# A change to a kernel

A Trainium2 kernel in Tile. Each change is traced through the code before it is run; then its result is given, and at the end why.

## The inputs

From the reference program:

~~~python
D_MODEL = 1024
BATCH = 1
SEQ = 1024
DEPTH = 1
DEC_BATCH = 1
DEC_SEQ = 64
PAST_LEN = 512
CHUNK = 64
Q_BLOCK = 128
NORM_EPS = 1e-6
SSM_D_INNER = 2 * D_MODEL
SSM_HEAD_DIM = 64
SSM_HEADS = SSM_D_INNER // SSM_HEAD_DIM
SSM_GROUPS = 4
SSM_HEADS_PER_GROUP = SSM_HEADS // SSM_GROUPS
SSM_D_STATE = 128
SSM_CONV = 4
SSM_CONV_DIM = SSM_D_INNER + 2 * SSM_GROUPS * SSM_D_STATE
DT_MIN = 1e-3
DT_MAX = 1e-1
ATT_HEADS = 8
ATT_HEAD_DIM = 64
ATT_QK_WIDTH = 2 * ATT_HEADS * ATT_HEAD_DIM
ATT_V_WIDTH = ATT_HEADS * 2 * ATT_HEAD_DIM
ROPE_THETA = 500000.0
ROT_DIM = ATT_HEAD_DIM // 4
D_FF = 2816
FFN_CONV = 3
IN_SIZES = (SSM_D_INNER, SSM_CONV_DIM, SSM_HEADS, ATT_QK_WIDTH, ATT_QK_WIDTH, ATT_V_WIDTH, D_MODEL, D_MODEL)
IN_WIDTH = sum(IN_SIZES)
kernel_name = "hybrid_ssd_diffattn_convffn_stream_step"
~~~

The reference program's inputs, by name, type and shape:

~~~text
x_prompt: float32 [1, 1024, 1024]
x_sample: float32 [1, 64, 1024]
cache_k: float32 [1, 1, 512, 16, 64]
cache_v: float32 [1, 1, 512, 8, 128]
state_ssm: float32 [1, 1, 32, 64, 128]
state_ssm_conv: float32 [1, 1, 3, 3072]
state_ffn_conv: float32 [1, 1, 2, 2816]
norm_mix_w: float32 [1, 1024]
w_in: float32 [1, 1024, 10272]
ssm_conv_w: float32 [1, 4, 3072]
ssm_conv_b: float32 [1, 3072]
ssm_dt_bias: float32 [1, 32]
ssm_a_log: float32 [1, 32]
ssm_d: float32 [1, 32]
ssm_norm_w: float32 [1, 2048]
q_norm_w: float32 [1, 64]
k_norm_w: float32 [1, 64]
lambda_q1: float32 [1, 64]
lambda_k1: float32 [1, 64]
lambda_q2: float32 [1, 64]
lambda_k2: float32 [1, 64]
subln_w: float32 [1, 128]
w_branch_ssm: float32 [1, 2048, 1024]
w_branch_attn: float32 [1, 1024, 1024]
w_out: float32 [1, 1024, 1024]
norm_ffn_w: float32 [1, 1024]
w_up: float32 [1, 1024, 5632]
ffn_conv_w: float32 [1, 3, 2816]
ffn_conv_b: float32 [1, 2816]
w_down: float32 [1, 2816, 1024]
~~~

## The kernel

This version passes the check below. Parts that the changes do not touch are left out, as marked.

~~~python
import math
from itertools import chain
from contextlib import ExitStack
import concourse.bass as bass
import concourse.tile as tile
from concourse import mybir
from concourse._compat import with_exitstack
F32 = mybir.dt.float32
R32 = mybir.dt.float32r
AF = mybir.ActivationFunctionType
ALU = mybir.AluOpType
AX = mybir.AxisListType
PSUM = bass.MemoryType.PSUM
DRAM = bass.MemoryType.DRAM
P = 128
D = 1024
KT = D // P
TP, TS = 1024, 64
T = TP + TS
PAST = 512
WIDE = ((0, 384), (384, 384), (768, 320))
HT = T // 2
# ... lines 23 to 33 left out
ORD = (0, 1, 5, 2, 3, 4, 6)
QW = T // 4
ROWS = dict(fa=4, fb=4, fu=4, fs=2, fp=3, fh=2)
PARTS = ("b11", "t2", "b21", "t3", "t1", "t4", "b22")
FPADW = 2 + TP + 2 + TS
# ... lines 39 to 51 left out
DEEP = 2
PROBS = 5
RAW = 6
IN_ROWS = dict(fs=2, fu=2, fp=4, fc=3, fx=2, ss=2)
ZS = 3
AHEAD_IN = 100
AHEAD = 100
ZR = 3
# ... lines 60 to 66 stand in the diff
         + [("z", i) for i in range(ZS)] + [x for i in range(ZS) for x in (*(("c", 4 * i + j) for j in range(4)), ("z", ZS + i))])
O_MIX, O_FFN, O_CW, O_CB, O_SN, O_D = 0, 8, 16, 112, 136, 152
O_QN, O_KN, O_FW, O_FB, O_CS = 168, 176, 184, 250, 272
O_FS, O_DTB, O_AL, O_SUB, O_LAM = 344, 388, 420, 452, 580
N_PRM = 836
@with_exitstack
def hybrid_layer(ctx: ExitStack, tc: tile.TileContext, xT, xt, prm, cst, rope, wvd, win, wbs, wba, wout, wup, wdn,
                 ckT, cv, st0, yT, kT, v, ssm, conv, ffn):
    nc = tc.nc
    V, S, G, PE = nc.vector, nc.scalar, nc.gpsimd, nc.tensor
    act = S.activation
    load = nc.sync.dma_start
    dram = ctx.enter_context(tc.tile_pool(name="dram", bufs=1, space=DRAM))
    cp = ctx.enter_context(tc.tile_pool(name="cp", bufs=1))
    def scratch(name, shape, dt=F32):
        return dram.tile(shape, dt, name=name, tag=name)
    q_st, k_st = (scratch(n, [2 * D, T]) for n in ("q_st", "k_st"))
    q_r, k_r = (scratch(n, [D, T]) for n in ("q_r", "k_r"))
    c_st = scratch("c_st", [2 * D, PAST])
    p_sc = {n: scratch(f"p_{n}", [4 * P, HT]) for n in ("t3", "t1", "t4", "b22", "b12")}
    m_sc, n_sc = scratch("m_sc", [D, T]), scratch("n_sc", [D, T])
    x_sc = scratch("x_sc", [3 * D, T])
    o_sc, y_sc = scratch("o_sc", [2 * D, T]), scratch("y_sc", [3 * D, T])
    z_sc, g_sc = scratch("z_sc", [2 * D, T]), scratch("g_sc", [2 * D, T])
    a_sc = scratch("a_sc", [9, 32, P])
    r_sc = scratch("r_sc", [9, P])
    h_sc = scratch("h_sc", [DFF, T])
    t_sc = scratch("t_sc", [DFF, T])
    par = cp.tile([P, N_PRM], F32, name="par")
    con = cp.tile([P, 4 * P], F32, name="con")
    ident, ones, tri, blk = (con[:, i * P : (i + 1) * P] for i in range(4))
    eps_t = cp.tile([P, 1], F32, name="eps_t")
    V.memset(eps_t, EPS)
    def col(o):
        return par[:, o : o + 1]
    pm = ctx.enter_context(tc.tile_pool(name="pm", bufs=2, space=PSUM))
    more, at_bank = (None, 0), 0
    def acc(w):
        nonlocal at_bank
        pool, n = more
        at_bank = (at_bank + 1) % (n + 2)
        pool, tag = (pool, "mx") if at_bank < n else (pm, "mm")
        t = pool.tile([P, 512], F32, name=tag, tag=tag)
        return t[:, :w]
    wp = tc.alloc_tile_pool(name="wp", bufs=1, side="right")
    extra, turn, ahead, quick = None, 0, AHEAD_IN, QUICK
    def weight_tiles(k, m, pool=None):
        nonlocal turn
# ... lines 115 to 117 left out
        w = p.tile([P, WMAX], F32, name="w_f", tag="w_f", bufs=b)
        hi = p.tile([P, WMAX], R32, name="w_hi", tag="w_hi", bufs=b)
# ... lines 120 to 128 left out
    def product(ps, terms):
        n = len(terms)
        for i, (a_hi, a_lo, b_hi, b_lo) in enumerate(terms):
            PE.matmul(ps, a_hi, b_hi, start=i == 0, stop=False)
            PE.matmul(ps, a_hi, b_lo, start=False, stop=False)
            PE.matmul(ps, a_lo, b_hi, start=False, stop=i == n - 1)
    def product_over(ps, w_hi, w_lo, rows_of):
        product(ps, [(w_hi[:, k], w_lo[:, k], *rows_of[k]) for k in range(KT)])
    def project(block, evac):
        w_hi, w_lo = weights(block, KT, P)
        for (c, w), rows_of in zip(CH, plain):
            ps = acc(w)
# ... lines 141 to 144 left out
    def units_of(name, s, at=None):
# ... lines 146 to 149 left out
    def branch(stage, side, src, wts, gates, adds, out, step=1):
        def next_to(m, c, w):
            tiles = []
            for d, r0 in ([(g_sc, gates)] if gates is not None else []) + [(d, 0) for d in adds]:
                t = side()[:, :w]
                load(out=t, in_=d[r0 + P * m : r0 + P * (m + 1), c : c + w])
                tiles.append(t)
# ... lines 157 to 161 left out
        for i, (c, w) in enumerate(CH):
            tiles = {(f"b{h + 1}{i // 2 + 1}", i % 2): units_of(f"b{h + 1}{i // 2 + 1}", i % 2) for h in range(2)}
            parts.append(k_rows(tiles, i // 2, i % 2))
            for k in range(0, KT, step):
                if stage is None:
                    for u, t in enumerate(tiles[f"b{k // 4 + 1}{i // 2 + 1}", i % 2]):
# ... lines 168 to 175 left out
        for ms in TURNS:
            wt = [weights(wts[m], KT, P) for m in ms]
            for (c, w), rows_of in zip(CH, parts):
                for m, (w_hi, w_lo) in zip(ms, wt):
                    beside = ready.pop((m, c)) if (m, c) in ready else next_to(m, c, w)
                    if gates == 0:
                        seen["tanh"] = act(beside[0], beside[0], AF.Tanh, scale=0.5)
                    to = beside[0] if beside else side()[:, :w]
                    ps = acc(w)
                    product_over(ps, w_hi, w_lo, rows_of)
                    with tc.high_priority(ahead):
                        if not beside:
# ... lines 188 to 190 left out
                        else:
                            V.tensor_tensor(out=beside[1], in0=beside[1], in1=ps, op=ALU.add)
                    if adds:
                        V.scalar_tensor_tensor(to, to, 1.0, beside[1], ALU.add, ALU.mult)
                        V.tensor_tensor(out=to, in0=to, in1=beside[2], op=ALU.add)
# ... lines 196 to 199 left out
    def run(gen):
        for _ in gen:
            pass
    def rstd_of(pool, out, mean, w, tag, scale=1.0, top=384, t=None):
        t = t or [pool.tile([P, top], F32, name=f"{tag}{i}", tag=f"{tag}{i}") for i in range(2)]
        u, r = (x[: out.shape[0], :w] for x in t)
        act(u, mean, AF.Ln, bias=eps_t[: out.shape[0]], scale=scale)
        act(r, u, AF.Exp, scale=-0.5)
        act(u, r, AF.Square, scale=math.sqrt(0.5 * scale))
        V.scalar_tensor_tensor(u, mean, EPS / scale, u, ALU.add, ALU.mult)
        V.scalar_tensor_tensor(out, u, -1.5, r, ALU.add, ALU.mult)
    dq = tc.alloc_tile_pool(name="dq", bufs=1)
    nacum, decs = (dq.tile([P, 9, 32], F32, name=n) for n in ("nacum", "decs"))
    dtt = dq.tile([P, 2, 9, 32], F32, name="dtt")
    dt_tok, dtw = dtt[:, 0], dtt[:, 1]
    conv_o = dq.tile([P, CONV_TILES, 6], F32, name="conv_o")
    xn_pool = tc.alloc_tile_pool(name="xn", bufs=1)
    xn = [[xn_pool.tile([P, KT, w], R32, name=f"xn_{u}{x}", tag=f"{u}{x}") for u in ("hi", "lo")] for x, (c, w) in enumerate(WIDE)]
# ... lines 218 to 220 left out
    ps1 = None
    psv = tc.alloc_tile_pool(name="psv", bufs=6, space=PSUM)
    more = psv, 6
    def stat(w):
        t = ps1.tile([P, 512], F32, name="st", tag="st")
        return t[:, :w]
    nx = tc.alloc_tile_pool(name="nx", bufs=1, side="right")
    st = tc.alloc_tile_pool(name="st", bufs=1, side="right")
# ... lines 229 to 232 left out
    with tc.high_priority(QUICK):
        load(out=par[:, :O_CW], in_=prm[:, :O_CW])
        V.tensor_scalar_mul(par[:, :O_CW], par[:, :O_CW], -1.0)
    load(out=par[:, O_DTB:O_AL], in_=prm[:, O_DTB:O_AL])
    def plain_rows():
        c = 0
        for x, w in enumerate(NORM):
# ... lines 240 to 244 left out
            for k in range(KT):
                hi, lo = (t[:, k, c % 384 : c % 384 + w] for t in xn[c // 384])
                act(hi, xc[:, k, :w], AF.Copy, scale=col(O_MIX + k))
# ... lines 248 to 253 left out
    def token_roots():
        V.memset(rtok, 1.0)
        for a, b in ROOTS:
            for i in range(a, b):
                n = min(P, T - i * P)
# ... lines 259 to 263 left out
    def staged(name):
        return st.tile([P, 384], F32, name=name, tag="zr", bufs=ZR)
    def values(f, w2, dt=None):
        m = 256 if dt is None else 272
        for i in range(9):
            n = min(P, T - i * P)
            ps = acc(m)[:n]
# ... lines 271 to 273 left out
            with tc.high_priority(quick or ahead):
                act(vo[:n], ps[:, :256], AF.Copy, scale=rtok[:n, i : i + 1])
                if dt is not None:
                    V.scalar_tensor_tensor(dt[:n, i, 16 * f : 16 * f + 16], ps[:, 256:], rtok[:n, i : i + 1],
                                           par[:n, O_DTB + 16 * f : O_DTB + 16 * f + 16], ALU.mult, ALU.add)
            load(out=v[P * i : P * i + n, 256 * f : 256 * (f + 1)], in_=vo[:n])
            yield
    V.memset(dtw[TS:, 8], 0.0)
    more_rows, roots = plain_rows(), token_roots()
    w2 = [weight_tiles(4, 272) for u in range(2)]
    with tc.high_priority(QUICK):
        for u, by in enumerate((1, 2)):
            next(more_rows)
            for k in range(0, 4, by):
                load(out=w2[u][0][:, k : k + by], in_=wvd[u].rearrange("p (k m) -> p k m", k=4)[:, k : k + by])
        for u, by in enumerate((1, 2)):
            w, hi, lo = w2[u]
            for k in range(0, 4, by):
                for _ in range(by):
                    next(more_rows)
                S.copy(hi[:, k : k + by], w[:, k : k + by])
                V.tensor_tensor(out=lo[:, k : k + by], in0=w[:, k : k + by], in1=hi[:, k : k + by], op=ALU.subtract)
    next(roots)
    by_k = lambda sets: [[t[:, k] for t in s[-2:]] for s in sets for k in range(4)]
    two = [values(0, by_k(w2), dtw)]
    ahead = QUICK
    next(two[0])
    ahead = AHEAD_IN
    with tc.high_priority(SOON):
        next(more_rows)
    next(roots)
    for _ in range(LEAD):
        next(two[0])
    two.append(values(1, by_k([weights(wvd[2 + u], 4, 272, p) for u, p in enumerate((extra, first))]), dtw))
    next(two[1])
    run(more_rows)
    run(roots)
    for i in range(8):
        for u in two:
            next(u, None)
        if i == 3:
            load(out=con, in_=cst)
            for a, b in ((O_CW, O_DTB), (O_AL, N_PRM)):
                load(out=par[:, a:b], in_=prm[:, a:b])
            for a, b, by in ((O_SN, O_SN + 4 * ZS, -1.0), (O_SN + 4 * ZS, O_D, -0.5), (O_QN, O_FW, -1.0)):
                V.tensor_scalar_mul(par[:, a:b], par[:, a:b], by)
    for u in two:
        run(u)
    quick = None
    psv.release()
    ps1 = s1.enter_context(tc.tile_pool(name="ps1", bufs=1, space=PSUM))
    more = s1.enter_context(tc.tile_pool(name="psx", bufs=5, space=PSUM)), 5
    first.release()
    extra.release()
    st.release()
    nx.release()
    extra = None
    un1 = tc.alloc_tile_pool(name="xq", bufs=1, side="right")
    st = tc.alloc_tile_pool(name="st", bufs=1, side="right")
    raw = tc.alloc_tile_pool(name="raw", bufs=1, side="right")
    un2 = None
    ps = stat(P)
    PE.matmul(ps[:9], rtok, ident, start=True, stop=True)
    S.copy(rt, ps[:9])
    load(out=r_sc, in_=rt)
    load(out=rrow, in_=r_sc.rearrange("a b -> (a b)")[:T].unsqueeze(0).to_broadcast([P, T]))
    w2 = [weights(win[B_V + u], 4, 256) for u in range(2)]
    third = values(2, by_k(w2))
# ... lines 342 to 344 left out
        w = wp.tile([P, WMAX], F32, name="w_f", tag="w_f", bufs=2)[:, :1024]
# ... lines 346 to 351 left out
    fourth = values(3, w3)
# ... lines 353 to 355 left out
        V.tensor_tensor(out=lo, in0=src, in1=hi, op=ALU.subtract)
# ... lines 357 to 361 left out
    for s in range(2):
        parts["t2", s] = units_of("t2", s, "b12")
    def raw_row(name):
        return raw.tile([P, T], F32, name=name, tag="raw", bufs=RAW)
    def rooted(k):
        x = [raw_row("xr") for _ in range(2)]
# ... lines 368 to 371 left out
        t, u = raw_row("xt1"), raw_row("xt3")
        (b11, b12), (b21, b22), (t1, t2), (t3, t4) = ((y[:, :HT], y[:, HT:]) for y in (*x, t, u))
# ... lines 374 to 377 left out
        V.tensor_tensor(out=t1, in0=b12, in1=b11, op=ALU.subtract)
        put("b21", b21)
        yield
        V.tensor_tensor(out=t2, in0=b22, in1=t1, op=ALU.subtract)
        V.tensor_tensor(out=t3, in0=b22, in1=b12, op=ALU.subtract)
        V.tensor_tensor(out=t4, in0=b21, in1=t2, op=ALU.subtract)
        put("t2", t2)
# ... lines 385 to 436 stand in the diff
    ahead = AHEAD
    raw.release()
    st.release()
    rr.release()
# ... lines 441 to 443 left out
    rows_r = tc.alloc_tile_pool(name="rg", bufs=1, side="right")
    def row(tag, name, dt=F32):
        if tag == "fa":
            return rows_l.tile([P, KT * P], dt, name=name, tag=tag, bufs=4)
        w = {"fp": HT + 6, "fc": HT + 3, "ss": T, "fs": 4 * P}.get(tag, HT)
        return rows_r.tile([P, w], dt, name=name, tag=tag, bufs=IN_ROWS[tag])
    def couple(t, n=2):
        return t[:, : n * QW].rearrange("p (a t) -> p a t", a=n)
    def left_parts(blocks, early=None, by=G, order=(0, 1, 2, 3)):
        a = []
        for src in blocks:
            w = wp.tile([P, WMAX], F32, name="w_f", tag="w_f", bufs=2)
# ... lines 456 to 459 left out
        s1, s2 = (row("fs", x)[:, :n] for x in ("ws1", "ws2"))
        by.tensor_tensor(out=s1, in0=q21, in1=q22, op=ALU.add)
        by.tensor_tensor(out=s2, in0=s1, in1=q11, op=ALU.subtract)
        def own(src):
            t = row("fa", "wh", R32)
# ... lines 465 to 467 left out
        def shared():
            t = [wp.tile([P, WMAX], R32, name=x, tag=x, bufs=2) for x in ("w_hi", "w_lo")]
            for i, src in enumerate((s1, q22)):
# ... lines 471 to 486 left out
        by.tensor_tensor(out=s2, in0=q12, in1=s2, op=ALU.subtract)
        hi, lo = (wp.tile([P, WMAX], R32, name=x, tag=x, bufs=2)[:, :n] for x in ("w_hi", "w_lo"))
        split(hi, lo, s2)
        yield 6, (hi, lo)
    def more_left(f):
        x = next(coming, None)
# ... lines 493 to 496 left out
    seen = {}
# ... lines 498 to 505 left out
    def load_part(n, at=None):
# ... lines 507 to 510 left out
    def in_pair(n):
        kind, j = INPUT[n]
        u1, u2 = row("fx" if n == 1 else "fu", "u1"), row("fu", "u2")
        banks, out = {}, {}
        def pile(key, p, s, start):
            if start:
                banks[key, s] = acc(W2[s])
            ps, w, b = banks[key, s], left[n][p], parts[PARTS[p], s]
# ... lines 519 to 526 stand in the diff
                out[r, c] = row("fp", "pre")
            a, w = O2[s], W2[s]
            if kind != "c":
                return [(out[r, c][:, a : a + w], slice(0, w))]
            if c == 0 or s == 0:
                return [(out[r, c][:, 3 + a : 3 + a + w], slice(0, w))]
            m = TP - HT - a
            return [(out[r, c][:, 3 + a : 3 + a + m], slice(0, m)), (out[r, c][:, 6 + a + m : 6 + a + w], slice(m, w))]
        def conv(r, c):
            f, pre, m = 2 * j + r, out[r, c], TP - HT
# ... lines 537 to 539 left out
            else:
                G.tensor_copy(pre[:, 0:3], out[r, 0][:, HT : HT + 3])
                G.tensor_copy(pre[:, m + 3 : m + 6], par[:, O_CS + 3 * f : O_CS + 3 * f + 3])
# ... lines 543 to 545 left out
            cc = row("fc", "cc")
            act(cc[:, :n], pre[:, :n], AF.Identity, bias=col(O_CB + f), scale=cw(0))
# ... lines 548 to 552 left out
            else:
                load(out=x_sc[P * f : P * (f + 1), HT:TP], in_=cc[:, :m])
                load(out=x_sc[P * f : P * (f + 1), TP:], in_=cc[:, m + 3 : HT + 3])
        def done(r, c):
            cs = slice(HT * c, HT * (c + 1))
            if kind == "c":
                if (r, c) == (1, 1):
                    return
                conv(r, c)
                if (r, c) == (1, 0):
                    conv(1, 1)
                return
            t = out[r, c][:, :HT]
            f = 2 * j + r
            if kind == "z":
                act(t, t, AF.Silu)
            else:
                if kind not in squares:
                    squares[kind] = row("ss", "ss")
                ss = squares[kind][:, cs]
                if (kind, c) not in begun_squares:
                    begun_squares.add((kind, c))
                    act(ss, t, AF.Square)
                else:
                    sq = row("fc", "sq")[:, :HT]
                    act(sq, t, AF.Square)
                    V.tensor_tensor(out=ss, in0=ss, in1=sq, op=ALU.add)
            load(out={"z": z_sc, "q": q_r, "k": k_r}[kind][P * f : P * (f + 1), cs], in_=t)
        at = yield
        for _ in range(14):
# ... lines 583 to 586 left out
            elif p == 1:
                seen["read"] = V.tensor_tensor(out=u2[:, us], in0=pile("b", p, s, True), in1=u1[:, us], op=ALU.add)
            elif p == 3:
                seen["read"] = V.tensor_tensor(out=u1[:, us], in0=pile("b", p, s, False), in1=u1[:, us], op=ALU.add)
            else:
# ... lines 592 to 594 left out
                for dst, x in to(r, c, s):
                    if u is None:
                        S.copy(dst, ps[:, x])
                    else:
                        seen["read"] = V.tensor_tensor(out=dst, in0=ps[:, x], in1=u[:, us][:, x], op=ALU.add)
# ... lines 600 to 605 stand in the diff
            now, due = due, (finish, prepare())
            if now is not None:
                with tc.issue_after(seen["read"].ins):
                    now[0](*now[1])
            yield
        with tc.issue_after(seen["read"].ins):
            due[0](*due[1])
        yield
    def finishing(kind):
        d, to, keep, wcol = {"q": (q_r, q_st, None, lambda j: wq8[:, j : j + 1]),
                             "k": (k_r, k_st, kT, lambda j: col(O_KN + j))}[kind]
        yield
        yield
# ... lines 619 to 625 stand in the diff
        def put(x, hi, j, n, c, w):
            rows_at = lambda y, r0: y[r0 + P * j : r0 + P * (j + n), c : c + w].rearrange("(j p) t -> p j t", p=P)
            if keep is not None:
                load(out=rows_at(keep, 0), in_=x)
            lo = x.bitcast(R32)
            split(hi, lo, x)
            for u, y in enumerate((hi, lo)):
                load(out=rows_at(to, D * u), in_=y.bitcast(F32))
        def part_of(j, c):
            def prepare():
                x = row("fx", "x")
                load(out=x, in_=d[P * j : P * (j + 1), c : c + HT])
                return x,
            def finish(x):
                V.scalar_tensor_tensor(x, x, wcol(j), rs[:, c : c + HT], ALU.mult, ALU.mult)
                put(x.unsqueeze(1), row("fc", "xh", R32)[:, :HT].unsqueeze(1), j, 1, c, HT)
            return prepare, finish
        def turned(c):
            def prepare():
                x, cosine = couple(row("fx", "x")), couple(row("fc", "rp"))
# ... lines 646 to 648 left out
            def finish(x, cosine):
                for j in range(2):
                    V.scalar_tensor_tensor(x[:, j], x[:, j], wcol(j), rs[:, c : c + QW], ALU.mult, ALU.mult)
                co, si = (cosine[:, i].unsqueeze(1).to_broadcast([P, 2, QW]) for i in range(2))
                t = row("fc", "rt")
# ... lines 654 to 660 left out
        yield from in_turn([part_of(j, c) for j in range(2, KT) for c in (0, HT)])
        for c in range(0, T, QW):
            yield from in_turn([turned(c)])
    def cached_keys():
        def part_of(j):
            def prepare():
                x = row("fx", "x")[:, :PAST]
                load(out=x, in_=ckT[P * j : P * (j + 1), :])
                return x,
            def finish(x):
                hi = row("fc", "xh", R32)[:, :PAST]
                split(hi, x.bitcast(R32), x)
                for u, y in enumerate((hi, x)):
                    load(out=c_st[D * u + P * j : D * u + P * (j + 1), :], in_=y.bitcast(F32))
            return prepare, finish
        yield from in_turn([part_of(j) for j in range(KT)])
    def begun_in(n):
# ... lines 678 to 683 stand in the diff
    left = {}
    coming = in_parts(0, early[0])
    for _ in range(7):
        more_left(0)
# ... lines 688 to 693 left out
        for at in both:
            pairs[i].send(at)
    for p, s in rest:
        pairs[0].send((p, s))
        if s == 1:
# ... lines 699 to 705 stand in the diff
        for at, (p, s) in enumerate(rest if n == 1 else [(p, s) for p in range(7) for s in range(2)]):
# ... lines 707 to 721 stand in the diff
    rows_l.release()
    un2.release()
    st = tc.alloc_tile_pool(name="st", bufs=1, side="right")
    s1.close()
    more = None, 0
    def gate_tiles(tiles):
        for j in tiles:
            def evac(ps, c, w):
# ... lines 730 to 732 left out
                else:
                    act(gt, ps, AF.Tanh, scale=0.5)
                seen["stored"] = load(out=g_sc[P * j : P * (j + 1), c : c + w], in_=gt)
            yield from project(win[B_G + j], evac)
    def z_tiles(tiles):
        for j in tiles:
            def evac(ps, c, w):
                zr = staged("zr")[:, :w]
                seen["tanh"] = act(zr, ps, AF.Tanh, scale=0.5)
                V.scalar_tensor_tensor(zr, zr, 1.0, ps, ALU.add, ALU.mult)
                seen["stored"] = load(out=z_sc[P * j : P * (j + 1), c : c + w], in_=zr)
            yield from project(win[B_Z + j], evac)
    def stream():
        for kind, which in ORDER:
            if kind == "g" and which[0] < KT:
                with tc.issue_after(seen["tanh"].ins):
# ... lines 749 to 751 left out
        for _ in CH:
            for u in two:
                yield next(u)
    filler, spare = stream(), 0.0
    def fill(rate):
        nonlocal spare
        spare += rate
        while spare > 0:
            w = next(filler, None)
            if w is None:
                break
            spare -= w / UNIT
    with (tc.tile_pool(name="ak", bufs=1) as ak, tc.tile_pool(name="at", bufs=1) as at,
          tc.tile_pool(name="psc", bufs=1, space=PSUM) as psc, tc.tile_pool(name="psa", bufs=1, space=PSUM) as pa):
        def head_tiles(h):
# ... lines 767 to 774 left out
            sides = ((0, 512), (512, T))
# ... lines 776 to 787 left out
            def values_of():
                load(out=v_t[:, :8], in_=v[0:TP, P * h : P * (h + 1)].rearrange("(a p) e -> p a e", p=P))
                load(out=v_t[:TS, 8], in_=v[TP:T, P * h : P * (h + 1)])
# ... lines 791 to 794 left out
            if h == 0:
# ... lines 796 to 799 left out
                later.append(cached)
# ... lines 801 to 808 left out
        def attend(h, i, tiles, o_t, ssq, s0):
            q_t, kh_t, kl_t, ch_t, cl_t, v_t, cv_t = tiles
            n = min(P, T - i * P)
            nk = P * (i + 1) if i < 8 else PAST + TS
            sm = at.tile([P, 2], F32, name="sm", tag="sm", bufs=4)
            mx = at.tile([P, 2], F32, name="mx", tag="mx", bufs=4)
            both = None
            sc = []
            for c in range(2):
# ... lines 818 to 823 left out
                sc.append(ps)
                for a in range(0, nk, 512):
# ... lines 826 to 830 left out
                    else:
                        r_hi, r_lo = kh_t[c][1][:, TP - 512 :], kl_t[c][1][:, TP - 512 :]
                    lhs = q_t[c][i // 4 > 0][:, P * i - 512 * (i > 3) : P * i - 512 * (i > 3) + n]
                    PE.matmul(ps[:n, a : a + b], lhs, r_hi, start=True, stop=False)
                    seen["scores"] = PE.matmul(ps[:n, a : a + b], lhs, r_lo, start=False, stop=True)
# ... lines 836 to 844 left out
            for c in range(2):
                p_t = at.tile([P, 1024], F32, name="p_t", tag="p_t", bufs=PROBS)
                dst = s0[:n, i : i + 1] if c == 0 else sm[:n, 0:1]
                act(p_t[:n, :nk], sc[c][:n, :nk], AF.Exp, bias=mx[:n, c : c + 1], accum_out=dst)
                pr.append(p_t)
            V.reciprocal(sm[:n, 1:2], sm[:n, 0:1])
# ... lines 851 to 855 left out
            for b0 in range(0, nb, 4):
                pt = pa.tile([P, 512], F32, name="pt", tag="pt", bufs=2)
                a4 = at.tile([P, 512], F32, name="a_t", tag="a_t", bufs=AT)
                a_t.append(a4)
                full = 0
                for b in range(b0, min(nb, b0 + 4)):
                    kw = min(P, nk - b * P)
                    PE.transpose(pt[:kw, (b - b0) * P : (b - b0) * P + n], pr[1][:n, b * P : b * P + kw], ident[:n, :n])
                    full += kw == P
                m3 = lambda x, k: x.rearrange("p (a b) -> p a b", b=P)[:, :k, :n]
                if full:
                    if (i + b0 // 4) % 2:
                        S.copy(m3(a4, full), m3(pt, full))
                    else:
# ... lines 870 to 875 stand in the diff
                if i < 8:
                    rhs = v_t[:, b]
                elif b < 4:
                    rhs = cv_t[:, b]
                else:
                    rhs = v_t[:TS, 8]
                PE.matmul(po[:n, :P], a_t[b // 4][:kw, b % 4 * P : b % 4 * P + n], rhs, start=b == 0, stop=b == nb - 1)
            S.copy(o_t[:n, i], po[:n, :P])
            act(po[:n, P : 2 * P], po[:n, :P], AF.Square, accum_out=ssq[:n, i : i + 1])
            yield
        def head_out(h, o_t, ssq, s0):
            ms, rs, t0, t1 = (at.tile([P, 9], F32, name=n, tag=n, bufs=2) for n in ("ms", "ors", "on0", "on1"))
            V.tensor_tensor(out=ms, in0=s0, in1=s0, op=ALU.mult)
            V.tensor_scalar(ms, ms, EPS * 128, None, ALU.mult)
            V.tensor_tensor(out=ms, in0=ms, in1=ssq, op=ALU.add)
            act(t0, ms, AF.Ln, scale=1.0 / 128)
            act(t0, t0, AF.Exp, scale=-0.5)
            V.tensor_scalar(ms, ms, -0.5 / 128, None, ALU.mult)
# ... lines 894 to 905 stand in the diff
                S.copy(hi, pt[:, :w])
# ... lines 907 to 912 stand in the diff
        with tc.issue_after(seen["stored"].ins):
            later.pop()()
        lam = at.tile([P, 4], F32, name="lam")
        lt = at.tile([P, 512], F32, name="lt", tag="a_t", bufs=AT)[:, :64]
        wsub = at.tile([P, P], F32, name="wsub")
        V.tensor_scalar_mul(wsub, par[:, O_SUB : O_SUB + P], 1.0 - LAMBDA_INIT)
        for i in range(2):
            a = O_LAM + 128 * i
            V.tensor_tensor(out=lt, in0=par[:, a : a + 64], in1=par[:, a + 64 : a + 128], op=ALU.mult)
            V.reduce_sum(lam[:, i : i + 1], lt, axis=AX.X)
            act(lam[:, i : i + 1], lam[:, i : i + 1], AF.Exp)
# ... lines 924 to 937 stand in the diff
                    tiles = head_tiles(h)
            elif h:
                tiles = head_tiles(h)
            o_t = at.tile([P, 9, P], F32, name="o_t", tag="o_t", bufs=2)
            ssq = at.tile([P, 9], F32, name="ssq", tag="ssq", bufs=2)
            s0 = at.tile([P, 9], F32, name="s0", tag="s0", bufs=2)
            V.memset(ssq, 1.0)
            V.memset(s0, 1.0)
# ... lines 946 to 965 stand in the diff
        def fetch(g, c, w):
            t = sin.tile([P, 6, 384], F32, name="in", tag="in", bufs=2)
            for u in range(2):
                load(out=t[:, u, :w], in_=x_sc[P * (16 + 4 * u + g) : P * (17 + 4 * u + g), c : c + w])
# ... lines 970 to 975 left out
        def ask(i, g, c, w, o):
            ch, h8 = (c + o) // P, slice(8 * g, 8 * g + 8)
            L = P if ch < 8 else TS
            bc = sin.tile([P, 8, P], F32, name="bc", tag="bc", bufs=4)
            load(out=bc[:, :, :L], in_=a_sc[ch, h8, :L].unsqueeze(0).to_broadcast([P, 8, L]))
            return bc
        def front(g, ch, o, bx, xs, bc):
            L = P if ch < 8 else TS
# ... lines 984 to 986 left out
            for u in range(2):
                half = slice(64 * u, 64 * u + 64)
                act(e2[half, :, :L], bc.rearrange("p (j u) t -> p u j t", u=2)[half, u, :, :L], AF.Exp)
            tr = psi.tile([P, 512], F32, name="tr", tag="tr")
            for j in range(4):
                PE.transpose(tr[:L, P * j : P * (j + 1)], xs[:, j, cs], ident)
            cb = psi.tile([P, 512], F32, name="cb", tag="cb")
            PE.transpose(cb[:L, 0:P], bx[:, 0, cs], ident)
            PE.matmul(cb[:L, P : P + L], bx[:, 0, cs], bx[:, 1, cs], start=True, stop=True)
# ... lines 996 to 999 left out
            tr3 = tr[:L].rearrange("p (e q) -> p e q", e=8).unsqueeze(1).to_broadcast([L, 2, 8, 64])
            V.tensor_tensor(out=xx[:L], in0=tr3, in1=dtt[:L, :, ch, h8].unsqueeze(3).to_broadcast([L, 2, 8, 64]), op=ALU.mult)
            G.affine_select(bc[:L, :, :L], bc[:L, :, :L], [[0, 8], [1, L]], ALU.is_ge, -1e30, base=0, channel_multiplier=-1)
            for e in range(8):
                act(bc[:L, e, :L], bc[:L, e, :L], AF.Exp, bias=nacum[:L, ch, 8 * g + e : 8 * g + e + 1])
            V.tensor_tensor(out=bc[:L, :, :L], in0=bc[:L, :, :L], in1=b_cb[:L, P : P + L].unsqueeze(1).to_broadcast([L, 8, L]), op=ALU.mult)
            return L, cs, bc, e2, b_cb, xdt, xw
        def back(g, ch, bx, y, state, start, L, cs, bc, e2, b_cb, xdt, xw):
            h8 = slice(8 * g, 8 * g + 8)
            yi = psi.tile([P, 4, P], F32, name="yi", tag="yi")
            for e in range(8):
                u = 64 * (e % 2)
                PE.matmul(yi[u : u + 64, e // 2, :L], xdt[:L, e], bc[:L, e, :L], start=True, stop=True)
            if ch == 8:
                state = start
            if state is not None:
                ye = pss.tile([P, 4, P], F32, name="ye", tag="ye")
                for j in range(4):
                    PE.matmul(ye[:, j, :L], state[:, P * j : P * (j + 1)], bx[:, 1, cs], start=True, stop=True)
# ... lines 1019 to 1023 left out
            PE.matmul(up, b_cb[:L, :P], xw[:L].rearrange("p e q -> p (e q)"), start=True, stop=True)
# ... lines 1025 to 1027 left out
            else:
                G.tensor_tensor(out=new.rearrange("p (e q) -> p e q", e=8), in0=state.rearrange("p (e q) -> p e q", e=8),
                                in1=decs[:, ch, h8].unsqueeze(2).to_broadcast([P, 8, 64]), op=ALU.mult)
                V.tensor_tensor(out=new, in0=new, in1=up, op=ALU.add)
            if ch >= 7:
                ends.append((ssm[ch - 7, :, 512 * g : 512 * (g + 1)], new))
# ... lines 1034 to 1041 left out
        def normed(g, c, w, xs, zt, y):
            ps = psi.tile([P, 512], F32, name="gst", tag="cb")[:, :w]
            PE.matmul(ps, ones, zt[:, 0], start=True, stop=True)
            rs = sp.tile([P, 384], F32, name="grs", tag="grs", bufs=2)[:, :w]
            with tc.high_priority(ahead):
                S.copy(rs, ps)
            rstd_of(sp, rs, rs, w, "gn", (1.0 if g < ZS else 0.25) / 512)
            return rs
        def scaled(g, c, w, xs, zt, y, rs):
            for j in range(4):
                V.scalar_tensor_tensor(y[:, j], y[:, j], col(O_SN + 4 * g + j), rs, ALU.mult, ALU.mult)
# ... lines 1053 to 1061 left out
            for u, t in enumerate((zt, y)):
# ... lines 1063 to 1065 left out
        def scan():
            spans = [(g, c, w) for g in range(4) for c, w in WIDE]
            steps = [(i, g, c, w, o) for i, (g, c, w) in enumerate(spans) for o in range(0, w, P)]
            got, due = [fetch(*x) for x in spans[:2]], None
            asked = [ask(*x) for x in steps[:3]]
            gates = [fetch_z(*x) for x in spans[:2]]
            def begin(n):
                if n == len(steps):
                    return None
                if n and n + 2 < len(steps):
                    asked.append(ask(*steps[n + 2]))
                i, g, c, w, o = steps[n]
                return front(g, (c + o) // P, o, *got[i], asked[n])
            coming = begin(0)
            for n, (i, g, c, w, o) in enumerate(steps):
                now, coming = coming, begin(n + 1)
                while ends:
                    d, t = ends.pop()
# ... lines 1084 to 1093 left out
                if o == 1 * P and due is not None:
                    rs = normed(*due)
                if o == 2 * P and due is not None:
                    scaled(*due, rs)
                    if i + 1 < len(spans):
                        gates.append(fetch_z(*spans[i + 1]))
                if c + o + P >= min(c + w, T):
# ... lines 1101 to 1104 left out
                    if i + 2 < len(spans):
                        got.append(fetch(*spans[i + 2]))
# ... lines 1107 to 1117 left out
        def branch_tiles():
            nonlocal bs
            bs = tc.alloc_tile_pool(name="bs", bufs=1, side="right")
            yield from branch(None, side, o_sc, wba, D, (), store(m_sc), 4)
            yield from branch(None, side, y_sc[: 2 * D], wbs[0], None, (), store(n_sc), 4)
        bs, late = None, chain(filler, branch_tiles())
        for i in scan():
            if i == BRANCH_AT and late is not None:
                filler, late = late, None
            fill(SCAN_STEPS)
        load(out=conv, in_=conv_o)
# ... lines 1129 to 1132 left out
    def unit(pool, tag):
# ... lines 1134 to 1156 left out
    def row(tag, name, dt=F32):
        w = {"fa": 4 * QW, "fb": 4 * QW + 8, "fp": 2 * QW + 4}.get(tag, 2 * QW)
        return rows.tile([P, w], dt, name=name, tag=tag, bufs=ROWS[tag])
# ... lines 1160 to 1164 left out
        w = wp.tile([P, WMAX], F32, name="w_f", tag="w_f", bufs=2)[:, :1024]
# ... lines 1166 to 1176 left out
        w_hi, w_lo = kept[m]
# ... lines 1178 to 1198 left out
    def norm(q):
        ps = psf.tile([P, 512], F32, name="st2", tag="st2")[:, :QW]
# ... lines 1201 to 1203 left out
        rs = t[1][:, :QW]
# ... lines 1205 to 1212 left out
    def differences(s):
        (b11, b21), (b12, b22) = x1[s], x1[2 + s]
        t2 = unit(*home[("t3", "b22")[s], 1][0]).bitcast(F32)
        V.tensor_tensor(out=b11, in0=b12, in1=b11, op=ALU.subtract)
        V.tensor_tensor(out=t2, in0=b22, in1=b11, op=ALU.subtract)
        part("t2", s, t2)
        yield
        V.tensor_tensor(out=b12, in0=b22, in1=b12, op=ALU.subtract)
# ... lines 1221 to 1224 left out
        V.tensor_tensor(out=b21, in0=b21, in1=t2, op=ALU.subtract)
# ... lines 1226 to 1248 left out
    third, fourth, firsts = norm(2), norm(3), differences(0)
# ... lines 1250 to 1266 left out
    def pair(f):
# ... lines 1268 to 1274 left out
        def pile(key, p, s, start):
# ... lines 1276 to 1278 left out
            for k in range(4):
                c = slice(P * k, P * (k + 1))
                for i, (x, y) in enumerate(((0, 0), (0, 1), (1, 0))):
                    PE.matmul(ps, w[x][:, c], b[y][:, k], start=start and k == i == 0, stop=k == 3 and i == 2,
                              skip_group_check=not start)
# ... lines 1284 to 1297 left out
        at = yield
# ... lines 1299 to 1335 left out
    for at in early + rest[0]:
# ... lines 1337 to 1339 left out
    for at in early:
        pairs[1].send(at)
    for at in rest[1]:
# ... lines 1343 to 1351 left out
        V.tensor_tensor(out=b11, in0=b12, in1=b11, op=ALU.subtract)
        V.tensor_tensor(out=b12, in0=b22, in1=b12, op=ALU.subtract)
        V.tensor_tensor(out=b22, in0=b22, in1=b11, op=ALU.subtract)
        V.tensor_tensor(out=b21, in0=b21, in1=b22, op=ALU.subtract)
# ... lines 1356 to 1358 left out
    parts, held, spare = {}, {}, []
# ... lines 1360 to 1366 left out
        load(out=raw, in_=d[r : r + P * n, QW * (2 * c + s) : QW * (2 * c + s + 1)].rearrange("(k p) t -> p k t", p=P))
        split(hi, lo, raw)
        parts[g, s, p] = hi, lo
        held[s, p] = at
# ... lines 1371 to 1389 left out
    def down_pair(i):
# ... lines 1391 to 1407 left out
        at = yield
        while at is not None:
# ... lines 1410 to 1416 left out
            for k in range(n):
                c = slice(P * k, P * (k + 1))
                for j, (y, z) in enumerate(((0, 0), (0, 1), (1, 0))):
                    PE.matmul(ps, w[y][:, c], b[z][:, k], start=start and k == j == 0, stop=k == n - 1 and j == 2,
                              skip_group_check=not start)
# ... lines 1422 to 1438 left out
                V.tensor_tensor(out=quadrant(5, "fp")[:, qs], in0=banks["d", s], in1=u1[:, qs], op=ALU.add)
# ... lines 1440 to 1447 left out
    for f in range(1, FT):
        coming = up_parts(f + 1) if f + 1 < FT else down_parts(0)
        u = pairs[1] if f == 1 else begun(f)
        steps = [(p, s) for p in range(7) for s in range(2)]
        if f == 1:
            steps = [(p, s) for p in (1, 3, 4, 5, 6) for s in range(2)]
        elif f + 1 == FT:
            steps = [(p, s) for s in range(2) for p in range(7)]
# ... lines 1456 to 1458 left out
        for at, (p, s) in enumerate(steps):
# ... lines 1460 to 1471 left out
    load(out=ffn, in_=ffn_o)
    spare.append(None)
    for i in range(4 * len(DOWN)):
# ... lines 1475 to 1478 left out
        steps = [(p, s) for p in range(7) for s in range(2)] if i % 4 in (1, 2) else [(p, s) for s in range(2) for p in ORD]
# ... lines 1480 to 1551 left out
def unpack(got):
# ... lines 1553 to 1558 left out
    st = ssm.reshape(2, P, 32, 64).transpose(0, 2, 3, 1)
# ... lines 1560 to 1564 left out
def kernel(**inputs):
# ... lines 1566 to 1572 left out
    for name, a in pack(inputs).items():
        arrays[f"in_{name}_dram"] = a
        args.append(nc.dram_tensor(f"in_{name}_dram", a.shape, _mybir.dt.from_np(a.dtype), kind="ExternalInput").ap())
    for i, (shape, dtype) in enumerate(_OUTS):
        dt = _mybir.dt.from_np(_np.dtype(dtype))
        args.append(nc.dram_tensor(f"out_{i}_dram", shape, dt, kind="ExternalOutput").ap())
# ... lines 1579 to 1582 left out
~~~

## The check

Each version is built for the chip and then run in the instruction-level simulator with its race detector on. The run must end, and the outputs must be finite and agree with the reference within bounds. A version can fail by a data race, a semaphore race, a deadlock, NaN or inf, wrong values, a read of memory that it has not written, or a refusal by the build. The simulator fills memory that was never written with NaN and refuses most reads of bytes that still belong to an earlier tile. Tile gives a tile its slot at its first write; tiles of one tag take their slots in the order in which the code first writes them, while other ready work may be reordered; a deadlock over slots is found when the kernel is built.

## Change 1, to the kernel above

~~~diff
--- before.py
+++ after.py
@@ -60,7 +60,7 @@
 LAST = 200
 FIRST = 4
 ATT_STEPS = 0.45
-SCAN_STEPS = 1.5
+SCAN_STEPS = 1.4
 BRANCH_AT = 4
 ORDER = (("g", (15, 14)), ("z", range(4 * ZS, 16)), ("g", range(13, 7, -1)), ("g", range(7, 1, -1)))
 INPUT = ([(k, i) for k in "qk" for i in range(4)]
@@ -385,52 +385,9 @@
         for n, y in (("t3", t3), ("t1", t1), ("t4", t4), ("b22", b22), ("b12", b12)):
             load(out=p_sc[n][P * k : P * (k + 1), :], in_=y)
         yield
-    def steps():
-        four = [raw_row(n) for n in ("da", "af")]
-        da, e, t = (four[0][:, 288 * i : 288 * (i + 1)].rearrange("p (a b) -> p a b", b=32) for i in range(3))
-        tail = raw_row("dt2")
-        t2 = tail[:, :288].rearrange("p (a b) -> p a b", b=32)
-        u = dtw
-        act(e, u, AF.Abs)
-        act(e, e, AF.Exp, scale=-1.0)
-        V.tensor_scalar_add(t, e, 2.0)
-        V.reciprocal(t, t)
-        V.tensor_tensor(out=t, in0=t, in1=e, op=ALU.mult)
-        V.tensor_tensor(out=t2, in0=t, in1=t, op=ALU.mult)
-        V.tensor_scalar(e, t2, 1.0 / 17, None, ALU.mult)
-        for n in (15, 13, 11, 9, 7, 5, 3):
-            V.scalar_tensor_tensor(e, e, 1.0 / n, t2, ALU.add, ALU.mult)
-        V.scalar_tensor_tensor(e, e, 1.0, t, ALU.add, ALU.mult)
-        V.tensor_scalar_max(u, u, 0.0)
-        V.scalar_tensor_tensor(dt_tok, e, 2.0, u, ALU.mult, ALU.add)
-        an = tail[:, 288:320]
-        act(an, par[:, O_AL : O_AL + 32], AF.Exp)
-        V.scalar_tensor_tensor(da, dt_tok, -1.0, an.unsqueeze(1).to_broadcast([P, 9, 32]), ALU.mult, ALU.mult)
-        V.memset(da[TS:, 8, :], 0.0)
-        flat = lambda x: x.rearrange("p a b -> p (a b)")
-        pa = acc(288)
-        PE.matmul(pa, tri, flat(da), start=True, stop=True)
-        V.tensor_scalar(flat(nacum), pa, -1.0, None, ALU.mult)
-        pl = acc(288)
-        PE.matmul(pl, ones, flat(da), start=True, stop=True)
-        act(flat(decs), pl, AF.Exp)
-        V.tensor_tensor(out=flat(dtw), in0=pl, in1=flat(nacum), op=ALU.add)
-        act(dtw, dtw, AF.Exp)
-        V.tensor_tensor(out=dtw, in0=dtw, in1=dt_tok, op=ALU.mult)
-        af = four[1][:32]
-        for c, w in WIDE:
-            pf = acc(512)
-            for i in range(c // P, -(-(c + w) // P)):
-                n = min(P, T - i * P)
-                PE.matmul(pf[:32, i * P - c : i * P - c + n], da[:n, i], tri[:n, :n], start=True, stop=True)
-            V.tensor_copy(af[:, c : c + w], pf[:32, :w])
-        load(out=a_sc[:8].rearrange("c h t -> h c t"), in_=af[:, :TP].rearrange("h (c t) -> h c t", t=P))
-        load(out=a_sc[8, :, :TS], in_=af[:, TP:T])
     making = chain(*(rooted(k) for k in range(4)))
-    for i, u in enumerate(chain(third, fourth)):
+    for u in chain(third, fourth):
         next(making, None)
-        if i == 9:
-            steps()
     run(making)
     wq8 = cp.tile([P, 8], F32, name="wq8")
     V.tensor_scalar_mul(wq8, par[:, O_QN : O_QN + 8], 0.125)
@@ -519,8 +476,8 @@
             for k in range(4):
                 c = slice(P * k, P * (k + 1))
                 for i, (x, y) in enumerate(((0, 0), (0, 1), (1, 0))):
-                    PE.matmul(ps, w[x][:, c], b[y][:, k], start=start and k == i == 0, stop=k == 3 and i == 2,
-                              skip_group_check=not start)
+                    seen["mm"] = PE.matmul(ps, w[x][:, c], b[y][:, k], start=start and k == i == 0, stop=k == 3 and i == 2,
+                                           skip_group_check=not start)
             return ps
         def to(r, c, s):
             if (r, c) not in out:
@@ -600,6 +557,56 @@
                 if s == 1:
                     done(r, c)
             at = yield
+    def steps():
+        flat = [four[:, 288 * i : 288 * (i + 1)] for i in range(3)] + [row("fx", "dt2")[:, :288]]
+        da, e, t, t2 = (x.rearrange("p (a b) -> p a b", b=32) for x in flat)
+        u = dtw
+        act(e, u, AF.Abs)
+        act(e, e, AF.Exp, scale=-1.0)
+        V.tensor_scalar_add(t, e, 2.0)
+        V.reciprocal(t, t)
+        V.tensor_tensor(out=t, in0=t, in1=e, op=ALU.mult)
+        V.tensor_tensor(out=t2, in0=t, in1=t, op=ALU.mult)
+        yield
+        V.tensor_scalar(e, t2, 1.0 / 17, None, ALU.mult)
+        for n in (15, 13, 11, 9, 7, 5, 3):
+            V.scalar_tensor_tensor(e, e, 1.0 / n, t2, ALU.add, ALU.mult)
+        yield
+        V.scalar_tensor_tensor(e, e, 1.0, t, ALU.add, ALU.mult)
+        V.tensor_scalar_max(u, u, 0.0)
+        V.scalar_tensor_tensor(dt_tok, e, 2.0, u, ALU.mult, ALU.add)
+        an = four[:, 864:896]
+        act(an, par[:, O_AL : O_AL + 32], AF.Exp)
+        V.scalar_tensor_tensor(da, dt_tok, -1.0, an.unsqueeze(1).to_broadcast([P, 9, 32]), ALU.mult, ALU.mult)
+        V.memset(da[TS:, 8, :], 0.0)
+        yield
+        flat = lambda x: x.rearrange("p a b -> p (a b)")
+        pa = stat(288)
+        with tc.issue_after(seen["mm"].ins):
+            PE.matmul(pa, tri, flat(da), start=True, stop=True)
+        V.tensor_scalar(flat(nacum), pa, -1.0, None, ALU.mult)
+        yield
+        pl = stat(288)
+        with tc.issue_after(seen["mm"].ins):
+            PE.matmul(pl, ones, flat(da), start=True, stop=True)
+        act(flat(decs), pl, AF.Exp)
+        V.tensor_tensor(out=flat(dtw), in0=pl, in1=flat(nacum), op=ALU.add)
+        act(dtw, dtw, AF.Exp)
+        V.tensor_tensor(out=dtw, in0=dtw, in1=dt_tok, op=ALU.mult)
+        yield
+        for c, w in WIDE:
+            af = row("fc", "af")[:32, :w]
+            pf = stat(512)
+            with tc.issue_after(seen["mm"].ins):
+                for i in range(c // P, -(-(c + w) // P)):
+                    n = min(P, T - i * P)
+                    PE.matmul(pf[:32, i * P - c : i * P - c + n], da[:n, i], tri[:n, :n], start=True, stop=True)
+            V.tensor_copy(af, pf[:32, :w])
+            m = (min(c + w, TP) - c) // P
+            load(out=a_sc[c // P : c // P + m].rearrange("c h t -> h c t"), in_=af[:, : P * m].rearrange("h (c t) -> h c t", t=P))
+            if c + w > TP:
+                load(out=a_sc[8, :, :TS], in_=af[:, P * m : P * m + TS])
+            yield
     def in_turn(items):
         due = None
         for prepare, finish in items:
@@ -619,7 +626,8 @@
         rs = squares[kind]
         for c, w in WIDE:
             ps = stat(w)
-            PE.matmul(ps, blk, rs[:, c : c + w], start=True, stop=True)
+            with tc.issue_after(seen["mm"].ins):
+                PE.matmul(ps, blk, rs[:, c : c + w], start=True, stop=True)
             t = [row("fx", "n1") for _ in range(2)]
             rstd_of(None, rs[:, c : c + w], ps, w, "qn", 1.0 / 64, t=t)
             yield
@@ -678,6 +686,7 @@
         u = in_pair(n)
         next(u)
         return u
+    four = row("ss", "st")
     early = [plain_left(0), plain_left(1)]
     for n in ("t3", "t1", "t4", "b22"):
         load_part(n)
@@ -699,7 +708,7 @@
             more_left(1)
     while len(left[1]) < 7:
         more_left(1)
-    beside = cached_keys()
+    beside = chain(steps(), cached_keys())
     for n in range(1, len(INPUT)):
         coming = in_parts(n + 1) if n + 1 < len(INPUT) else iter(())
         u = pairs[1] if n == 1 else begun_in(n)
@@ -707,15 +716,15 @@
             u.send((p, s))
             if s == 1:
                 more_left(n + 1)
-            if at % 2 == 0:
+            if at % 4 == 0:
                 next(beside, None)
             if n + 1 == len(INPUT) and (p, s) == (1, 1):
                 load_part("b12")
         while n + 1 < len(INPUT) and len(left[n + 1]) < 7:
             more_left(n + 1)
         del left[n]
-        if n in (3, 7):
-            beside = chain(beside, finishing("q" if n == 3 else "k"))
+        if n == 3:
+            beside = chain(finishing("q"), finishing("k"), beside)
     run(beside)
     plain = [k_rows(parts, c, s) for c in range(2) for s in range(2)]
     rows_r.release()
@@ -870,6 +879,7 @@
                         V.tensor_copy(m3(a4, full), m3(pt, full))
                 else:
                     V.tensor_copy(a4[:TS, :n], pt[:TS, :n])
+            yield
             po = pa.tile([P, 512], F32, name="po", tag="pt", bufs=2)
             for b in range(nb):
                 kw = min(P, nk - b * P)
@@ -894,12 +904,16 @@
             V.tensor_tensor(out=ms, in0=ms, in1=t0, op=ALU.mult)
             V.tensor_tensor(out=t1, in0=ms, in1=t0, op=ALU.mult)
             V.scalar_tensor_tensor(rs, t1, 1.5, t0, ALU.add, ALU.mult)
+            for i in range(9):
+                n = min(P, T - i * P)
+                V.scalar_tensor_tensor(o_t[:n, i], o_t[:n, i], rs[:n, i : i + 1], wsub[:n], ALU.mult, ALU.mult)
+            yield
+            yield
             for b0 in range(0, 9, 4):
                 pt = pa.tile([P, 512], F32, name="pt2", tag="pt", bufs=2)
                 top = min(9, b0 + 4)
                 for i in range(b0, top):
                     n = min(P, T - i * P)
-                    V.scalar_tensor_tensor(o_t[:n, i], o_t[:n, i], rs[:n, i : i + 1], wsub[:n], ALU.mult, ALU.mult)
                     PE.transpose(pt[:, (i - b0) * P : (i - b0) * P + n], o_t[:n, i], ident[:n, :n])
                 w = min(T, top * P) - b0 * P
                 hi, lo = (at.tile([P, 512], R32, name=n, tag="a_t", bufs=AT)[:, :w] for n in ("oh", "ol"))
@@ -907,6 +921,7 @@
                 V.tensor_tensor(out=lo, in0=pt[:, :w], in1=hi, op=ALU.subtract)
                 for u, t in enumerate((hi, lo)):
                     load(out=o_sc[D * u + P * h : D * u + P * (h + 1), b0 * P : b0 * P + w], in_=t.bitcast(F32))
+                yield
         fill(FIRST)
         later = []
         tiles = head_tiles(0)
@@ -924,14 +939,18 @@
         nlam = at.tile([P, 1], F32, name="nlam")
         V.tensor_tensor(out=nlam, in0=lam[:, 1:2], in1=lam[:, 0:1], op=ALU.subtract)
         V.tensor_scalar_add(nlam, nlam, -LAMBDA_INIT)
-        waiting = []
-        def settle(n):
+        waiting, ended = [], iter(())
+        def settle(n, rate=0.0):
+            nonlocal ended
             while len(waiting) > n:
                 unit, done = waiting.pop(0)
+                next(unit)
+                with tc.issue_after(seen["scores"].ins):
+                    fill(rate)
                 run(unit)
                 if done is not None:
-                    late.append(done)
-        late = []
+                    run(ended)
+                    ended = done()
         for h in range(8):
             if h == 1:
                 with tc.issue_after(seen["row"].ins):
@@ -946,20 +965,16 @@
             for x, i in enumerate(ATT_ORDER):
                 unit = attend(h, i, tiles, o_t, ssq, s0)
                 next(unit)
-                while late:
-                    late.pop(0)()
+                next(ended, None)
                 done = None
                 if i == ATT_ORDER[-1]:
                     done = lambda h=h, o=o_t, q=ssq, s=s0: head_out(h, o, q, s)
                 waiting.append((unit, done))
-                settle(DEEP)
-                with tc.issue_after(seen["scores"].ins):
-                    fill(ATT_STEPS)
+                settle(DEEP, ATT_STEPS)
                 if h == 0 and x < 3:
                     seen["row"] = seen["stored"]
         settle(0)
-        for f in late:
-            f()
+        run(ended)
     with (tc.tile_pool(name="sin", bufs=1) as sin, tc.tile_pool(name="sp", bufs=1) as sp,
           tc.tile_pool(name="psi", bufs=1, space=PSUM) as psi, tc.tile_pool(name="pss", bufs=1, space=PSUM) as pss):
         more = psi, 1
~~~

### Trace

1. The hunks, in order.
- `SCAN_STEPS` 1.5 to 1.4: the filler rate in the scan.
- `steps()` leaves the projection phase, where it used `raw` tiles and `acc`.
- `pile` records `seen["mm"]`.
- A new generator `steps()` uses `four`, one `fx` tile, `fc` tiles, PSUM `stat`, `dtt`, `nacum`, `decs` and `a_sc`.
- `finishing` puts its `blk` matmuls behind `seen["mm"]`.
- `four = row("ss", "st")`.
- `beside = chain(steps(), cached_keys())`.
- Calls of `beside` go from every second step to every fourth. After n = 3, `chain(finishing("q"), finishing("k"), beside)` puts the finishing work in front of the rest.
- `attend` gains a yield, `head_out` becomes a generator with its scaling first, and `settle` fills between the two halves of a unit and keeps `ended`.

2. `SCAN_STEPS` only changes how much `fill` issues. What `late` and `filler` have left after the scan falls in lines left out, so nothing printed turns on it.

3. Operands of the new `steps()`. A row of tag `ss` is T = 1088 columns. `da`, `e`, `t` take columns 0 to 863 and `an` takes 864 to 895, so they fit and do not overlap. `dt2` takes 288 of the HT = 544 columns of `fx`. `da` is written by the scalar_tensor_tensor and the memset before the `tri` and `ones` matmuls. `af` has w = 384, 384, 320 columns, within `fc` at 547. For c = 768, m = (1024 - 768)/128 = 2, so chunks 6 and 7 go out and then `af[:, 256:320]` goes to `a_sc[8]`. For c = 0 and 384, m = 3. All nine chunks are covered. The PSUM outputs have 288 or 512 fp32 columns, one bank at most. These operands are legal.

4. `stat` has one slot, tag `st`. `pa` is read by the `nacum` scaling before `pl` is written; `pl` is read by the Exp and the add before `pf` is written; each `pf` is copied before the next. Every reader is in the code ahead of the next first write, so this slot turns over.

5. Can the three `ss` tiles live in two slots? A slot is given at first write. The squares of q are first written in pair 0, `four` at the first call of `beside` in n = 1, and the squares of k in n = 4. `steps()` has these yields: after `t2`, after the polynomial, after the memset, after `nacum`, after `dtw`, and three in the `WIDE` loop, eight in all. Calls by the end of n = 3: with L entries in `rest`, ceil(L/4) for n = 1, then at = 0, 4, 8, 12 for n = 2 and again for n = 3, so 8 more. The eighth call issues the last reader of `four`, and it falls in n = 3 at the latest. The k squares can take its slot.

6. Does `finishing("k")` read its squares too early? `finishing("q")` yields 2 + 3 + 13 + 8 = 26 times: two opening yields, three for `WIDE`, 12 items plus one in `in_turn`, and four turned pieces of two. At four calls per n from n = 4, the 27th call comes in n = 10. The k pairs end with n = 7. `squares["k"]` and `k_r` are complete in code order.

7. What state is `beside` in when it is pushed behind the two finishing generators? The contents of `rest` are left out; it is looped over for pair 0, with `if s == 1: more_left(1)`, and again for pair 1, so it is taken to hold at least one entry. L from 1 to 14 gives 9 to 12 calls in total. The ninth call resumes `steps()` after its eighth yield, exhausts it and enters `cached_keys()`. So `cached_keys()` has had one to four calls by the end of n = 3.

8. In `in_turn`, each trip does `now, due = due, (finish, prepare())`, then finishes `now`, then yields. After one call item 0 is prepared and not finished. After three calls (L = 10, for instance) items 0 and 1 are finished and item 2 is only prepared. The closing `due[0](*due[1])` comes in the ninth call. So for every L from 1 to 14, one item is prepared and unfinished at the push.

9. What does that item hold? Its `prepare` does `x = row("fx", "x")[:, :PAST]` and loads it: first write, so it owns one `fx` slot. Its readers are in `finish`: `split(hi, x.bitcast(R32), x)` and the store of x to `c_st`. Those come in the code only after both finishing generators are exhausted. `IN_ROWS` gives `fx=2`, so one slot remains.

10. n = 4, third call of `finishing("q")`: `t = [row("fx", "n1") for _ in range(2)]`, then `rstd_of(..., t=t)`. `act(u, mean, AF.Ln, ...)` first writes t[0], which takes the second slot. `act(r, u, AF.Exp, scale=-0.5)` first writes t[1], which needs a third. t[0] cannot be released: the Exp reads it, the Square rewrites it, and the last `scalar_tensor_tensor(out, u, -1.5, r, ...)` reads u together with r. The only other holder is the pending cached x.

11. Can the scheduler pull the cached `finish` forward to free x? It first writes `hi = row("fc", "xh", R32)`. Tiles of one tag are first written in code order, so every earlier `fc` tile must come first. Among those are the `xh` tiles of `part_of` in `finishing("q")`, made from `x = row("fx", "x")`. These x tiles are themselves `fx` tiles whose first writes follow t[1]. So `hi` waits for `xh` of finishing, that waits for an `fx` tile after t[1], t[1] waits for the cached x, and the cached x waits for `hi`. The cycle is closed.

12. Could an older user of `fx` be the holder instead, leaving the pending tile harmless? `u1` of pair n = 1 and `dt2` are fully used before n = 4 and give their slots back. The two slots are still exactly two, and three tiles must be live at the Exp. In the earlier order, `chain(beside, finishing(...))`, the ninth call of `cached_keys` issued its last finish before `n1` was asked for, so the question did not arise there.

13. Attention hunks. `wsub` is written before any `head_out` runs. `settle` calls `next(unit)` for the transposes and `run(unit)` for the products, so each unit completes. With `pt` at two slots, the `pt` tiles are copied out before `po` is written. `ended` takes five yields, spread over calls in the next head, and `run(ended)` after `settle(0)` ends head 7. `o_t` has two slots and the old head is done well before the second next head. `AT` is left out, but `a_t` users are issued to completion in order. Nothing here fails before step 11.

14. Weighing. The `ss` slots, the new operands, `stat` and the attention generators close. The held `fx` tile does not: it follows from the call counts for any non-empty `rest`, and does not depend on timing. Since slots are assigned while the kernel is built, the forecast is a slot deadlock over `fx` (with `fc` in the cycle), found by the build before any simulation. The remaining doubt is the unseen content of `rest`.

Verdict before the run: it deadlocks (chance of passing: 4 in 100).

### Result

The version deadlocked.

~~~text
DeadlockException: Deadlock detected!
Tile b1201_8551 (needed by I-8552, InstDMACopy from kernel.py::466) is waiting for a slot of tag 'b1201' (without tag= or offset=, a tile's tag is its name) of pool 'xq' (bufs=1); all of that tag's slots are held by t201_925.
Tile b1211_8556 (needed by I-8557, InstDMACopy from kernel.py::466) is waiting for a slot of tag 'b1211' (without tag= or offset=, a tile's tag is its name) of pool 'xq' (bufs=1); all of that tag's slots are held by t211_927.
Tile n1_2830 (needed by I-2832, InstActivation from kernel.py::207) is waiting for a slot of tag 'fx' of pool 'rg' (bufs=2); all of that tag's slots are held by n1_2829, x_2648.
Tile st_2905 (needed by I-2906, InstMatmult from kernel.py::630) is waiting for a slot of tag 'st' (without tag= or offset=, a tile's tag is its name) of pool 'ps1' (bufs=1); all of that tag's slots are held by st_2827.
Tile pre_3372 (needed by I-3373, InstTensorTensor from kernel.py::556) is waiting for a slot of tag 'fp' of pool 'rg' (bufs=4); all of that tag's slots are held by pre_3096, pre_3141, pre_3175, pre_3299.
Tile w_hi_3479 (needed by I-3481, InstTensorCopy from kernel.py::355) is waiting for a slot of tag 'w_hi' (without tag= or offset=, a tile's tag is its name) of pool 'wp' (bufs=2); all of that tag's slots are held by w_hi_3203, w_hi_3400.
Tile u1_3483 (needed by I-3498, InstTensorCopy from kernel.py::543) is waiting for a slot of tag 'fu' of pool 'rg' (bufs=2); all of that tag's slots are held by u1_3207, u2_3208.
Tile w_f_3797 (needed by I-3798, InstDMACopy from kernel.py::414) is waiting for a slot of tag 'w_f' (without tag= or offset=, a tile's tag is its name) of pool 'wp' (bufs=2); all of that tag's slots are held by w_f_3521, w_f_3523.
Tile mx_3546 (needed by I-3547, InstMatmult from kernel.py::479) is waiting for a slot of tag 'mx' (without tag= or offset=, a tile's tag is its name) of pool 'psx' (bufs=5); all of that tag's slots are held by mx_3359, mx_3382, mx_3485, mx_3507, mx_3532.
[cut]
~~~

## Trying a fix

Steps 8 to 11 found it: n1_2830 is t[1], n1_2829 is t[0], and x_2648 is the prepared cached row, on both `fx` slots of `rg`. A repair must leave no cached row open at the push; starting `cached_keys()` last also keeps finishing first.

~~~diff
--- before.py
+++ after.py
@@ -709,5 +709,5 @@
     while len(left[1]) < 7:
         more_left(1)
-    beside = chain(steps(), cached_keys())
+    beside = steps()
     for n in range(1, len(INPUT)):
         coming = in_parts(n + 1) if n + 1 < len(INPUT) else iter(())
@@ -725,5 +725,5 @@
         del left[n]
         if n == 3:
-            beside = chain(finishing("q"), finishing("k"), beside)
+            beside = chain(beside, finishing("q"), finishing("k"), cached_keys())
     run(beside)
     plain = [k_rows(parts, c, s) for c in range(2) for s in range(2)]
~~~

At the push only `steps()` has run, with at most its exhausted end left, so both `fx` slots are free for the two `n1` tiles. Each `in_turn` closes before the next part opens. `finishing("k")` still begins in n = 10, and the cached rows follow, with `run(beside)` for any remainder. New overlap with `conv` on the three `fc` slots should turn over. Unseen attention and scan lines remain the main risk. Chance of passing: 85 in 100.

The patched version passed the check.

The pass confirms the cure for the check: both finishing generators run with no cached row prepared. "A repair must leave no cached row open at the push" is too strong; an open row is harmless if its `finish` is issued before `n1`. The patch gives up the early start: one to four calls by the end of n = 3 now do nothing, if `rest`, whose contents are left out, has 1 to 14 entries. The attention and `SCAN_STEPS` hunks were not tested alone, and the patched version was not run on a chip.

## Why change 1 failed

The deciding rule is Tile's: a tile takes its slot at its first write, and tiles of one tag are first written in code order. The limit `fx=2` and the order of the generators are the kernel's. Before the change, `cached_keys()` was called at every second step, at least 14 times by the end of n = 3, and it needs nine calls. So every cached `finish` was issued before the push, and `chain(beside, finishing(...))` would have kept an unfinished row ahead of `n1` in any case. The change makes fewer calls, gives the first eight to `steps()`, and turns the order of the chain round.

On a chip. The build stops while the instructions are being ordered, so no program exists and nothing reaches a chip.

On a chip. The build stops while the instructions are being ordered, so no program exists and nothing reaches a chip.

The trace in hindsight. The forecast of a slot deadlock held, by the right cause. Steps 8 to 11 decided it and hold. Step 7 rested on the unseen contents of `rest`; the cached row among the holders bears out that an item was pending. The `fc` part of step 11 is not in the printed message, which is cut. Step 13 leaned on the unprinted `AT`; the patched version has the same attention code and passes.

To carry over. When a change puts new generators in front of one already running, check which tile its suspended item still holds, and count the slots of that tag which the new generators need before the old one resumes. Check also whether first-write order within a tag keeps the release from moving ahead.
